# A change to a kernel

A Trainium2 kernel in Tile. Each change is traced through the code before it is run; then its result is given, and at the end why.

## The inputs

From the reference program:

~~~python
D_MODEL = 1024
BATCH = 1
SEQ = 256
DEPTH = 2
GRID_W = 64
HEAD_DIM = 128
ATTN_WIDTH = D_MODEL
N_HEADS = ATTN_WIDTH // HEAD_DIM
N_KV_HEADS = 2
GROUP = N_HEADS // N_KV_HEADS
KV_WIDTH = N_KV_HEADS * HEAD_DIM
Q_BLOCK = 128
ROPE_THETA = 10000.0
ROPE_HALF = HEAD_DIM // 2
POOL_WINDOWS = (2, 4, 8, 16)
N_POOL_GROUPS = 4
POOL_WIDTH = D_MODEL // 2
POOL_GROUP_DIM = POOL_WIDTH // N_POOL_GROUPS
IN_COLS = ATTN_WIDTH + 2 * KV_WIDTH + POOL_WIDTH + 2 * D_MODEL
N_PEER_HEADS = 8
PEER_QUERY_DIM = 512
SUBKEY_DIM = PEER_QUERY_DIM // 2
N_KEYS = 128
N_EXPERTS = N_KEYS * N_KEYS
PEER_TOPK = 16
TOKEN_BLOCK = 128
N_ADA = 6
EPS = 1e-6
DEPTH_2 = 4
N_MIXERS = 3
HEAD_DIM_2 = 64
ROT_DIM = HEAD_DIM_2 // 4
ROPE_THETA_2 = 500000.0
NORM_EPS = 1e-6
D_FF = 4 * D_MODEL
DIFF_HEADS = D_MODEL // (2 * HEAD_DIM_2)
DIFF_QK_WIDTH = DIFF_HEADS * 2 * HEAD_DIM_2
DIFF_V_DIM = 2 * HEAD_DIM_2
DIFF_IN = 2 * DIFF_QK_WIDTH + DIFF_HEADS * DIFF_V_DIM
DENSE_Q_BLOCK = 128
MOBA_TOPK = 3
def setup_inputs(seed=0):
    out = dict(first_inputs(seed))
    for name, value in second_inputs(seed + 1).items():
        if name != "x":
            out[name + "_2"] = value
    return out
def setup_inputs(seed=0):
    import zlib
    import numpy as np
    out = dict(_drawn_inputs(seed))
    spreads = {}
    factors = {'q_norm_w': 8.0,
     'k_norm_w': 8.0,
     'pool_scale': 2.972,
     'mlp_norm_g_2': 3.204,
     'diff_lam_q2_2': 4.059,
     'diff_subln_g_2': 3.852,
     'swa_b_in_2': 25.668,
     'swa_sinks_2': 18.377,
     'final_norm_g_2': 7.86}
    for name, (base, spread) in spreads.items():
        noise = np.random.default_rng([zlib.crc32(name.encode()), seed]).standard_normal(out[name].shape)
        drawn = base * np.exp(spread * noise) if base else spread * noise
        out[name] = __import__('jax').numpy.asarray(drawn.astype(out[name].dtype))
    for name, factor in factors.items():
        out[name] = (out[name] * factor).astype(out[name].dtype)
    return out
~~~

## The kernel

This version passes the check below. Parts that the changes do not touch are left out, as marked.

~~~python
import math
from contextlib import ExitStack
import numpy as np
import concourse.bass as bass
import concourse.tile as tile
from concourse import mybir
from concourse._compat import with_exitstack
from concourse.masks import make_identity
F32 = mybir.dt.float32
F32R = mybir.dt.float32r
BF16 = mybir.dt.bfloat16
I32 = mybir.dt.int32
# ... lines 13 to 17 left out
D = 1024
S = 256
NB = 2
# ... lines 21 to 29 left out
class Stream:
    def __init__(self, tc, raw, cut, bufs, ahead):
        self.tc, self.nc = tc, tc.nc
        self.raw, self.cut, self.bufs, self.ahead = raw, cut, bufs, ahead
        self.src, self.loaded, self.ready, self.pos = [], [], [], 0
# ... lines 35 to 38 left out
    def _load(self):
        r = self.raw.tile([128, 1024], F32, tag="raw", name="raw")
        self.nc.sync.dma_start(out=r, in_=self.src[len(self.loaded)][1])
        self.loaded.append(r)
    def _cut(self):
        nc = self.nc
        i = len(self.ready)
# ... lines 46 to 51 left out
        nc.vector.tensor_tensor(out=l, in0=r, in1=h.bitcast(F32), op=ALU.subtract)
        self.ready.append((h, l))
    def fill(self, ahead=None):
        while len(self.loaded) < min(len(self.src), self.pos + self.ahead + 2):
            self._load()
        while len(self.ready) < min(len(self.src), self.pos + (self.ahead if ahead is None else ahead)):
            self._cut()
    def get(self, key, ahead=None):
        self.fill(1 + (self.ahead if ahead is None else ahead))
        k, _ = self.src[self.pos]
        assert k == key, (k, key)
        out = self.ready[self.pos]
        self.ready[self.pos] = None
# ... lines 65 to 69 left out
def peer_transformer_kernel(ctx: ExitStack, tc: tile.TileContext, a: dict, out: bass.AP, upto=None):
    nc = tc.nc
    cst = ctx.enter_context(tc.tile_pool(name="cst", bufs=1))
# ... lines 73 to 84 left out
    def tr_ps(name="tr"):
        return pt.tile([128, 4, 128], F32, tag="tr", name=name)
# ... lines 87 to 89 left out
    for l in range(2):
# ... lines 91 to 99 left out
        W.plan("V", [a["expert_v"][l].rearrange("(i j) d -> j i d", j=128)[j] for j in range(128)])
# ... lines 101 to 103 left out
        to = tiles(f"{nm}_w_out_2", slot)
# ... lines 105 to 110 left out
    ident = cst.tile([128, 128], F32, name="ident")
    make_identity(nc, ident)
# ... lines 113 to 132 left out
    def cut2(hi, lo, src):
        nc.scalar.copy(hi, src)
        nc.vector.tensor_tensor(out=lo, in0=src, in1=hi.bitcast(F32), op=ALU.subtract)
# ... lines 136 to 141 left out
    class Sums:
        def __init__(self):
            self.ss = [sm.tile([128, 2], F32, tag=f"ss{b}", name=f"ss{b}") for b in range(NB)]
        def half(self, b, h):
            junk = act.tile([128, 512], BF16, tag="junk", name="junk", bufs=1)
            return nc.scalar.activation(out=junk, in_=X[:, b, h * 512:(h + 1) * 512], func=AF.Square,
                                        scale=D ** -0.5, accum_out=self.ss[b][:, h:h + 1])
# ... lines 149 to 155 left out
    class ModNorm:
# ... lines 157 to 160 left out
        def rows(self, dg2):
            self.t = {}
            for b in range(NB):
                r = self.sums.rstd(b)
                dg = dg2[b]
                nc.vector.tensor_scalar(out=dg, in0=ident, scalar1=r, scalar2=None, op0=ALU.mult)
# ... lines 167 to 173 left out
        def finish(self, A, B, xm2):
            xh = act.tile([128, 8, 256], F32R, tag="xh", name="xh")
            xl = act.tile([128, 8, 256], F32R, tag="xl", name="xl")
            for b in range(NB):
                bs = slice(b * 128, (b + 1) * 128)
                for q in range(2):
                    t, xm = self.t[b, q], xm2[q]
                    ks = slice(q * 4, q * 4 + 4)
                    on_act = (b, q) != (1, 0)
                    for j in range(4):
                        k = q * 4 + j
                        if on_act:
                            nc.scalar.activation(out=xm[:, j, :], in_=t[:, j, :], func=AF.Identity,
                                                 scale=A[:, k:k + 1], bias=B[:, k:k + 1])
# ... lines 188 to 190 left out
                    nc.vector.tensor_copy(xh[:, ks, bs], xm)
                    last = nc.vector.tensor_tensor(out=xl[:, ks, bs], in0=xm, in1=xh[:, ks, bs].bitcast(F32),
                                                       op=ALU.subtract)
            return xh, xl, last
    class Norm:
# ... lines 196 to 200 left out
        def half(self, b, h):
            self.sums.half(b, h)
            t = tr_ps()
            for j in range(4):
                k = h * 4 + j
                nc.tensor.transpose(t[:, j, :], X[:, b, k * 128:(k + 1) * 128], ident)
            bs = slice(b * 128, (b + 1) * 128)
            for j in range(4):
                k = h * 4 + j
                gk = self.g[:, k:k + 1]
                nc.scalar.activation(out=self.xh[:, k, bs], in_=t[:, j, :], func=AF.Copy, scale=gk)
                last = nc.vector.scalar_tensor_tensor(out=self.xl[:, k, bs], in0=t[:, j, :], scalar=gk,
                                                      in1=self.xh[:, k, bs].bitcast(F32),
                                                      op0=ALU.mult, op1=ALU.subtract)
# ... lines 215 to 217 left out
    def rows_gen(key, ngroups, ntiles, sh, sl, evac, hold=0, n0=0, lead=0):
        for n in range(n0, n0 + ngroups):
            pp = [mm_ps() for b in range(NB)]
            nk = ntiles * 2
            def part(b, i, t):
                h, l = t
                for j in range(2):
                    kc = 2 * i + j
                    bs = slice(b * 128, (b + 1) * 128)
                    js = slice(j * 512, (j + 1) * 512)
                    mm3(pp[b], sh[:, kc, bs], sl[:, kc, bs], h[:, js], l[:, js], kc == 0, kc == nk - 1)
# ... lines 229 to 251 left out
    def cols_out(key, ntiles, mh, ml, evac, nk=8):
        per = 1024 // (nk * 128)
        for n in range(ntiles):
# ... lines 255 to 257 left out
            for c in range(per):
                pc = p[:, c * 256:(c + 1) * 256]
                for k in range(nk):
                    s = slice(k * w + c * 128, k * w + c * 128 + 128)
# ... lines 262 to 275 left out
    def row_norm(sums, row, b):
        r = sums.rstd(b)
        for h in range(2):
            hs = slice(h * 512, (h + 1) * 512)
# ... lines 280 to 282 left out
    class Ada:
# ... lines 284 to 286 left out
        def steps(self, groups, acc_of, row_of=None):
            l = self.l
            for g in groups:
# ... lines 290 to 299 left out
                if g in (2, 5):
                    row = row_of()
                    nc.scalar.dma_start(out=row, in_=a["ada_b"][l:l + 1, g * D:(g + 1) * D].partition_broadcast(128))
                    for h in range(2):
                        hs = slice(h * 512, (h + 1) * 512)
# ... lines 305 to 308 left out
                else:
                    v = sm.tile([128, 8], F32, tag=f"col{g}", name=f"col{g}")
                    for h in range(2):
                        p = tr_ps()
                        for k in range(4):
                            kk = h * 4 + k
                            nc.tensor.transpose(p[:, k, :], acc[:, kk * 128:(kk + 1) * 128], ident)
# ... lines 316 to 319 left out
        def AB(self, first):
            sh, sc = self.col[first], self.col[first + 1]
            w = VN[f"nw{self.l}_{first}"]
            A = sm.tile([128, 8], F32, tag=f"A{first}", name=f"A{first}")
            nc.vector.scalar_tensor_tensor(out=A, in0=sc, scalar=1.0, in1=w, op0=ALU.add, op1=ALU.mult)
            return A, sh
    def drain(it):
        for _ in it:
            pass
    class Side:
        def __init__(self, it, total, tiles_):
            self.it, self.rate, self.acc = it, total / tiles_, 0.0
        def step(self):
            self.acc += self.rate
            while self.acc >= 1.0:
# ... lines 335 to 338 left out
    def transpose4(srcs, dst, eng="scalar"):
        t = tr_ps()
        n = len(srcs)
        for j, s_ in enumerate(srcs):
            nc.tensor.transpose(t[:, j, :], s_, ident)
        if eng == "scalar":
            nc.scalar.copy(dst, t[:, 0:n, :])
        else:
            nc.vector.tensor_copy(dst, t[:, 0:n, :])
    def mixer(l, nrm, ada):
        with ExitStack() as es:
            mx = es.enter_context(tc.tile_pool(name=f"mx{l}", bufs=1))
# ... lines 351 to 365 left out
            A, B = ada.AB(0)
            xh, xl, _ = nrm.finish(A, B, xm2())
# ... lines 368 to 382 left out
            qT = mx.tile([128, 8, 256], F32, tag="qT", name="qT")
# ... lines 384 to 387 left out
            def norm_rope(nm, p, nh, b, rdst):
# ... lines 389 to 391 left out
                sq = mx.tile([128, w], F32, tag="sq", name="sq", bufs=2)
                nc.scalar.activation(out=sq, in_=p, func=AF.Square)
                ss = sm.tile([128, nh], F32, tag="ssh", name="ssh")
                nc.vector.tensor_reduce(out=ss, in_=sq.rearrange("p (h d) -> p h d", h=nh), axis=AX.X, op=ALU.add)
                nc.gpsimd.tensor_scalar(out=ss, in0=ss, scalar1=1.0 / 128, scalar2=EPS, op0=ALU.mult, op1=ALU.add)
                rstd_of(rdst, ss, nh)
                m2 = sq
# ... lines 399 to 409 left out
            def ev_in(n, b, p):
                bs = slice(b * 128, (b + 1) * 128)
                if n == 0:
# ... lines 413 to 418 left out
                    transpose4([q[:, h * 128:(h + 1) * 128] for h in range(2)], kT[:, :, bs])
                elif n < 3:
                    h0 = (n - 1) * 4
                    q = norm_rope("q", p, 4, b, rq[b][:, h0:h0 + 4])
                    nc.gpsimd.tensor_scalar(out=rq[b][:, h0:h0 + 4], in0=rq[b][:, h0:h0 + 4],
                                            scalar1=128.0 ** -0.5, scalar2=None, op0=ALU.mult)
                    transpose4([q[:, h * 128:(h + 1) * 128] for h in range(4)], qT[:, h0:h0 + 4, bs])
# ... lines 426 to 429 left out
            def ev_gate(n, p):
                nc.scalar.activation(out=eg[:, n, :], in_=p[:, 0:256], func=AF.Tanh, scale=0.5)
# ... lines 432 to 434 left out
            oh = mx.tile([128, 8, 256], F32R, name="oh")
            ol = mx.tile([128, 8, 256], F32R, name="ol")
# ... lines 437 to 442 left out
            def pooling2(g):
# ... lines 444 to 446 left out
                nc.scalar.activation(out=ph[:, g, :], in_=p2[:, 0:256], func=AF.Copy, scale=sc)
                nc.vector.scalar_tensor_tensor(out=pl[:, g, :], in0=p2[:, 0:256], scalar=sc, in1=ph[:, g, :].bitcast(F32),
                                               op0=ALU.mult, op1=ALU.subtract)
            hd = {}
            def scores(hp):
                kv = hp // 2
                for b in range(NB):
                    s3 = mm_ps().rearrange("p (h k) -> p h k", h=2)
                    for i in range(2):
                        h = hp * 2 + i
                        nc.tensor.matmul(s3[:, i, :], qT[:, h, b * 128:(b + 1) * 128], kT[:, kv, :], start=True, stop=True)
# ... lines 458 to 463 left out
                    for i in range(2):
                        nc.scalar.activation(out=P[:, i, :], in_=s3[:, i, :], func=AF.Exp, scale=rr[:, i:i + 1],
# ... lines 466 to 470 left out
            def turn(hp):
                PT = mx.tile([128, 2, 2, 256], F32, tag="PT", name="PT", bufs=2)
                for b in range(NB):
                    P = hd.pop((hp, b))
                    t = tr_ps()
                    for i in range(2):
                        for kc in range(2):
                            nc.tensor.transpose(t[:, kc * 2 + i, :], P[:, i, kc * 128:(kc + 1) * 128], ident)
# ... lines 479 to 481 left out
            def values(hp):
                kv, PT = hp // 2, hd.pop(hp)
# ... lines 484 to 488 left out
                cut2(oh[:, hp * 2:hp * 2 + 2, :], ol[:, hp * 2:hp * 2 + 2, :], o3)
            def gate_tile(n):
                cols_out("gate", 1, xh, xl, lambda _, p: ev_gate(n, p))
# ... lines 492 to 510 left out
            assert n == 16
# ... lines 512 to 514 left out
            gh = mx.tile([128, 8, 256], F32R, tag="qT", name="gh")
# ... lines 516 to 524 left out
            def ev_ao(k, p):
# ... lines 526 to 529 left out
                nc.scalar.activation(out=gh[:, k, :], in_=t, func=AF.Copy, scale=0.5)
                nc.vector.scalar_tensor_tensor(out=gl[:, k, :], in0=t, scalar=0.5, in1=gh[:, k, :].bitcast(F32),
                                               op0=ALU.mult, op1=ALU.subtract)
            for i in range(4):
                cols_out("po", 1, ph, pl, lambda _, p, i=i: ev_po(i, p), nk=4)
                for c in range(2):
                    cols_out("ao", 1, oh, ol, lambda _, p, k=2 * i + c: ev_ao(k, p))
            while 2 not in ada.row:
# ... lines 538 to 540 left out
            for _ in range(4):
# ... lines 542 to 544 left out
            A, B = ada.AB(3)
# ... lines 546 to 549 left out
    def peer(l, xh, xl, ada, nxt_ada):
        with ExitStack() as es:
# ... lines 552 to 555 left out
            def carve(j0, j1):
                base = G[:, j0:j1, :].rearrange("p a b -> p (a b)")
                off = [0]
                def take(*dims, dt=F32):
                    n = math.prod(dims)
                    ap = base[:, off[0]:off[0] + n]
                    off[0] += n
                    assert off[0] <= (j1 - j0) * 256
# ... lines 564 to 596 left out
            def key_scores(hp):
                qt = qt2[hp % 2]
                if hp % 2 == 0:
                    sps["t"] = tr_ps("sps")
# ... lines 601 to 609 left out
            def ev_q(n, p):
# ... lines 611 to 616 left out
                if todo:
                    b, x = todo.pop(0)
# ... lines 619 to 621 left out
            def scatter(b, slot):
# ... lines 623 to 628 left out
                if slot % 16 == 0:
                    adds[b].append([])
# ... lines 631 to 636 left out
                adds[b][head].append(ins)
            def routing():
                while todo:
                    b, x = todo.pop(0)
                    top16(Ssc[b][:, x, :], val[b][:, x // 2, x % 2, :], idu[b][:, x // 2, x % 2, :])
                    yield
                for b in range(NB):
                    nc.vector.tensor_copy(idf[b], idu[b])
                    for h0 in (0, 4):
                        hs = slice(h0, h0 + 4)
                        for h in range(4):
                            nc.vector.tensor_tensor(out=cand[:, h], in0=val[b][:, h0 + h, 0, :, None].to_broadcast([128, 16, 16]),
                                                    in1=val[b][:, h0 + h, 1, None, :].to_broadcast([128, 16, 16]), op=ALU.add)
                            top16(cand[:, h].rearrange("p a b -> p (a b)"), ts[:, h, :], pos[:, h, :])
                            yield
                        gv = gate[:, b, h0 * 16:h0 * 16 + 64].rearrange("p (h k) -> p h k", h=4)
                        nc.vector.tensor_tensor(out=gv, in0=ts, in1=ts[:, :, 0:1].to_broadcast([128, 4, 16]), op=ALU.subtract)
# ... lines 654 to 672 left out
                        nc.vector.tensor_copy(cell[:, b, h0 * 16:h0 * 16 + 64].rearrange("p (h k) -> p h k", h=4), fin[0])
                        for s_ in range(64):
                            scatter(b, h0 * 16 + s_)
# ... lines 676 to 699 left out
            for j in range(128):
                if j == 80:
                    side.finish()
                def ev_u(_, p):
# ... lines 704 to 719 left out
            for j in range(128):
# ... lines 721 to 727 left out
                def part(b, h, h_, l_, vh, vl, j):
                    st_, hs = slice(b * 128, (b + 1) * 128), slice(h * 512, (h + 1) * 512)
# ... lines 730 to 738 left out
                t = W.get("V", min(2, 127 - j)) + (vh, vl, j)
# ... lines 740 to 743 left out
                else:
                    held.append(t)
# ... lines 746 to 749 left out
            for b in range(NB):
                for h in range(2):
                    part(b, h, *held[0])
                for h in range(2):
                    for t in held[1:]:
                        part(b, h, *t)
                    seen.append(add_x_row(b, h, acc[b][h], ada.row[5], nxt))
# ... lines 757 to 768 left out
    def tables2(pool):
# ... lines 770 to 784 left out
            ts_(out=dst, in0=dst, scalar1=-MAGIC, scalar2=None, op0=ALU.add)
        rnd(n, ang, 1.0 / (2 * math.pi))
        rnd(nh, n, 1.0 / 2048)
        ts_(out=nh, in0=nh, scalar1=2048.0, scalar2=None, op0=ALU.mult)
        nl = n
        nc.vector.tensor_tensor(out=nl, in0=n, in1=nh, op=ALU.subtract)
        r = ang
        for cpart in TWO_PI_PARTS:
            for nn in (nh, nl):
                ts_(out=t, in0=nn, scalar1=float(cpart), scalar2=None, op0=ALU.mult)
                nc.vector.tensor_tensor(out=r, in0=r, in1=t, op=ALU.subtract)
        C16 = cst.tile([128, 2, 16], F32, name="C16")
        S16 = cst.tile([128, 2, 16], F32, name="S16")
        LIM = 3.1415925
        ts_(out=t, in0=r, scalar1=math.pi / 2, scalar2=None, op0=ALU.add)
        ts_(out=nh, in0=t, scalar1=math.pi, scalar2=-2 * math.pi, op0=ALU.is_gt, op1=ALU.mult)
        nc.vector.tensor_tensor(out=t, in0=t, in1=nh, op=ALU.add)
        for src, dst in ((t, C16), (r, S16)):
            ts_(out=src, in0=src, scalar1=LIM, scalar2=-LIM, op0=ALU.min, op1=ALU.max)
            nc.scalar.activation(out=dst[:, :, 8:16], in_=src, func=AF.Sin)
        nc.vector.tensor_copy(C16[:, :, 0:8], C16[:, :, 8:16])
        ts_(out=S16[:, :, 0:8], in0=S16[:, :, 8:16], scalar1=-1.0, scalar2=None, op0=ALU.mult)
        return C16, S16
    def consts2(pool):
        idb = cst.tile([128, 128], BF16, name="idb")
        nc.vector.tensor_copy(idb, ident)
        zf = pool.tile([128, 256], F32, name="zf")
        nc.vector.memset(zf, 0.0)
        mf = pool.tile([128, 256], F32, name="mf")
        nc.gpsimd.affine_select(out=mf[:, 0:128], in_=zf[:, 0:128], pattern=[[1, 128]], base=0, channel_multiplier=-1,
                                compare_op=ALU.is_gt, fill=NEG)
        nc.gpsimd.affine_select(out=mf[:, 128:256], in_=zf[:, 128:256], pattern=[[-1, 128]], base=0, channel_multiplier=1,
                                compare_op=ALU.is_ge, fill=NEG)
        mb1 = cst.tile([128, 256], BF16, name="mb")
        nc.vector.tensor_copy(mb1, mf)
        mb = mb1[:, None, :].to_broadcast([128, 2, 256])
        lr = pool.tile([128, 2, 4, 64], F32, name="lr")
        nc.scalar.dma_start(out=lr, in_=a["lam"].partition_broadcast(128))
        pr = pool.tile([128, 2, 2, 64], F32, name="pr")
        nc.vector.tensor_tensor(out=pr, in0=lr[:, :, 0::2, :], in1=lr[:, :, 1::2, :], op=ALU.mult)
        sm_ = pool.tile([128, 2, 2], F32, name="lsum")
        nc.vector.tensor_reduce(out=sm_, in_=pr, axis=AX.X, op=ALU.add)
        nc.scalar.activation(out=sm_, in_=sm_, func=AF.Exp)
        nlam = cst.tile([128, 2], F32, name="nlam")
        for s_ in range(2):
            nc.vector.tensor_tensor(out=nlam[:, s_:s_ + 1], in0=sm_[:, s_, 1:2], in1=sm_[:, s_, 0:1], op=ALU.subtract)
            nc.vector.tensor_scalar(out=nlam[:, s_:s_ + 1], in0=nlam[:, s_:s_ + 1], scalar1=-DIFF_LI[s_], scalar2=None, op0=ALU.add)
        subg = cst.tile([128, 2], F32, name="subg")
        for s_ in range(2):
            nc.vector.tensor_scalar(out=subg[:, s_:s_ + 1], in0=VN[f"subg{s_}"], scalar1=1.0 - DIFF_LI[s_], scalar2=None, op0=ALU.mult)
        return idb, mb, nlam, subg
    def rope2(t3, b, C16, S16, pool, nm):
        n = t3.shape[1]
        m = pool.tile([128, n, 16], F32, tag="rm", name="rm", bufs=2)
        nc.vector.tensor_tensor(out=m[:, :, 0:8], in0=t3[:, :, 8:16], in1=S16[:, b, None, 0:8].to_broadcast([128, n, 8]), op=ALU.mult)
        nc.vector.tensor_tensor(out=m[:, :, 8:16], in0=t3[:, :, 0:8], in1=S16[:, b, None, 8:16].to_broadcast([128, n, 8]), op=ALU.mult)
        nc.vector.tensor_tensor(out=t3[:, :, 0:16], in0=t3[:, :, 0:16], in1=C16[:, b, None, :].to_broadcast([128, n, 16]), op=ALU.mult)
        nc.vector.tensor_tensor(out=t3[:, :, 0:16], in0=t3[:, :, 0:16], in1=m, op=ALU.add)
    def attn2(i, nrm, C16, S16, idb, mb, nlam, subg, nxt):
        kind = i % 3
        slot = i // 3
        xh, xl, rs = nrm.finish()
        with ExitStack() as es:
            mx = es.enter_context(tc.tile_pool(name=f"at{i}", bufs=1))
            r8 = []
            for b in range(NB):
                r_ = sm.tile([128, 1], F32, tag=f"r8{b}", name=f"r8{b}")
                last_r8 = nc.gpsimd.tensor_scalar(out=r_, in0=rs[b], scalar1=0.125, scalar2=None, op0=ALU.mult)
                r8.append(r_)
            qT = mx.tile([128, 8, 256], F32, name="qT")
            nkp = 2 if kind == 2 else 8
            kT = mx.tile([128, nkp, 2, 256], F32, name="kT")
            after(nc.gpsimd.memset(kT[0:64, :, 1, :], 0.0), last_r8)
            nc.gpsimd.memset(kT[64:128, :, 0, :], 0.0)
            V = mx.tile([128, 2, 1024], F32, name="V")
            oh = mx.tile([128, 8, 256], F32R, name="oh")
            ol = mx.tile([128, 8, 256], F32R, name="ol")
            if kind == 2:
                brow = mx.tile([128, 1280], F32, name="brow")
                nc.scalar.dma_start(out=brow, in_=a["swa_b_in"].partition_broadcast(128))
# ... lines 865 to 870 stand in the diff
                for j, s_ in enumerate(srcs):
                    nc.tensor.transpose(t[:, j, :], s_, ident)
                nc.scalar.copy(kT[0:64, g0:g0 + n, 0, bs], t[0:64, 0:n, :])
                nc.scalar.copy(kT[64:128, g0:g0 + n, 1, bs], t[64:128, 0:n, :])
            def qk_half(p, b, which, g, sc):
                bs = slice(b * 128, (b + 1) * 128)
                t = mx.tile([128, 512], F32, tag="qk", name="qk", bufs=3)
                if kind == 2:
                    nc.vector.scalar_tensor_tensor(out=t, in0=p, scalar=sc, in1=brow[:, g * 512:(g + 1) * 512],
                                                   op0=ALU.mult, op1=ALU.add)
                else:
                    nc.scalar.activation(out=t, in_=p, func=AF.Copy, scale=sc)
# ... lines 883 to 891 stand in the diff
                    h, l = W.get("qkv")
                    for b in range(NB):
                        for c in range(4):
                            kc = ti * 4 + c
                            bs = slice(b * 128, (b + 1) * 128)
                            cs = slice(c * 256, (c + 1) * 256)
                            mm3(pk[b][:, 0:256], xh[:, kc, bs], xl[:, kc, bs], h[:, cs], l[:, cs], kc == 0, kc == 7)
                for b in range(NB):
                    bs = slice(b * 128, (b + 1) * 128)
                    t = mx.tile([128, 256], F32, tag="kvt", name="kvt", bufs=2)
                    nc.vector.scalar_tensor_tensor(out=t, in0=pk[b][:, 0:256], scalar=rs[b], in1=brow[:, 1024:1280],
                                                   op0=ALU.mult, op1=ALU.add)
                    nc.scalar.copy(V[:, b, 0:128], t[:, 128:256])
                    rope2(t[:, 0:128].rearrange("p (m d) -> p m d", d=64), b, C16, S16, mx, "k")
                    kd = mx.tile([128, 2, 2, 64], F32, tag="kd", name="kd", bufs=2)
                    nc.vector.tensor_copy(kd, t[:, 0:128].rearrange("p (m d) -> p m d", d=64)[:, :, None, :].to_broadcast([128, 2, 2, 64]))
                    put_k([kd[:, c].rearrange("p a d -> p (a d)") for c in range(2)], 0, bs)
# ... lines 909 to 915 stand in the diff
                    if w == 0:
                        qk_half(p, b, "k", g, rs[b])
                    elif w == 1:
                        qk_half(p, b, "q", g, r8[b])
# ... lines 920 to 928 stand in the diff
                    po[n] = [mm_ps() for b in range(NB)]
                t = W.get("o")
                for b in range(NB):
                    for j in range(2):
                        kc, bs, js = 2 * i + j, slice(b * 128, (b + 1) * 128), slice(j * 512, (j + 1) * 512)
# ... lines 934 to 940 stand in the diff
                    next(fill)
                elif d < fills + 3 and values_done[0] >= 2 * (d - fills) + 2:
                    o_part(0, d - fills)
# ... lines 944 to 949 stand in the diff
                own = kind == 2 and b == 1
                nk = 256 if b == 1 else 128
                sp = mm_ps()
                s3 = sp[:, 0:2 * nk].rearrange("p (m k) -> p m k", m=2)
                kidx = h // 4 if kind == 2 else h
                nc.tensor.matmul(s3, qT[:, h, b * 128:(b + 1) * 128], kT[:, kidx, :, 0:nk], start=True, stop=False)
                if own:
                    nc.tensor.matmul(s3, idb, mb, start=False, stop=True)
                else:
                    nc.tensor.matmul(s3[:, :, nk - 128:nk], idb, mb[:, :, 128:256], start=False, stop=True)
                nm = sm.tile([128, 2], F32, tag="nm", name="nm", bufs=4)
                nc.vector.tensor_reduce(out=nm, in_=s3, axis=AX.X, op=ALU.max, negate=True)
                if kind == 2:
                    nc.vector.scalar_tensor_tensor(out=nm, in0=sink[:, 2 * h:2 * h + 2], scalar=-1.0, in1=nm, op0=ALU.mult, op1=ALU.min)
                P = mx.tile([128, 2, 256], F32, tag="P", name="P", bufs=6)
                su = sm.tile([128, 2], F32, tag="su", name="su", bufs=6)
                for c in range(2):
                    nc.scalar.activation(out=P[:, c, 0:nk], in_=s3[:, c, :], func=AF.Exp, bias=nm[:, c:c + 1],
                                         accum_out=su[:, c:c + 1])
                if kind == 2:
                    es_ = sm.tile([128, 2], F32, tag="es", name="es", bufs=4)
                    nc.vector.tensor_tensor(out=es_, in0=sink[:, 2 * h:2 * h + 2], in1=nm, op=ALU.add)
                    nc.scalar.activation(out=es_, in_=es_, func=AF.Exp)
                    nc.vector.tensor_tensor(out=su, in0=su, in1=es_, op=ALU.add)
                nc.vector.reciprocal(su, su)
                return P, su, nk
            hd = {}
            def soft(h):
                for b in range(NB):
                    P, su, nk = probs(h, b)
                    if kind == 0:
                        nc.vector.tensor_tensor(out=su[:, 1:2], in0=su[:, 1:2], in1=nlam[:, slot:slot + 1], op=ALU.mult)
                        nc.vector.tensor_scalar(out=P[:, 1, 0:nk], in0=P[:, 1, 0:nk], scalar1=su[:, 1:2], scalar2=None, op0=ALU.mult)
                        nc.vector.scalar_tensor_tensor(out=P[:, 0, 0:nk], in0=P[:, 0, 0:nk], scalar=su[:, 0:1], in1=P[:, 1, 0:nk],
                                                       op0=ALU.mult, op1=ALU.add)
                    else:
                        for c in range(2):
                            nc.vector.tensor_scalar(out=P[:, c, 0:nk], in0=P[:, c, 0:nk], scalar1=su[:, c:c + 1], scalar2=None, op0=ALU.mult)
                    hd[h, b] = P, nk
            def turn(h):
                if kind == 0:
                    PT = mx.tile([128, 3, 128], F32, tag="PT", name="PT", bufs=3)
                    t = tr_ps()
                    P0, P1 = hd.pop((h, 0))[0], hd.pop((h, 1))[0]
                    for c, (P, kc) in enumerate(((P0, 0), (P1, 0), (P1, 1))):
                        nc.tensor.transpose(t[:, c, :], P[:, 0, kc * 128:(kc + 1) * 128], ident)
                    nc.vector.tensor_copy(PT, t[:, 0:3, :])
                else:
                    PT = mx.tile([128, 2, 2, 256], F32, tag="PT", name="PT", bufs=3)
                    for b in range(NB):
                        P, nk = hd.pop((h, b))
                        t = tr_ps()
                        for kc in range(nk // 128):
                            for c in range(2):
                                nc.tensor.transpose(t[:, kc * 2 + c, :], P[:, c, kc * 128:(kc + 1) * 128], ident)
                        for kc in range(nk // 128):
                            nc.vector.tensor_copy(PT[:, kc, :, b * 128:(b + 1) * 128], t[:, kc * 2:kc * 2 + 2, :])
                hd[h] = PT
            pair = {}
            def values(h):
                PT = hd.pop(h)
                if kind == 0:
                    hh = h % 2
                    if hh == 0:
                        pair["p"] = mm_ps("ops")
                    vs = slice(h * 128, (h + 1) * 128)
                    o0, o1 = (pair["p"][:, c * 256 + hh * 128:c * 256 + hh * 128 + 128] for c in range(2))
                    nc.tensor.matmul(o0, PT[:, 0, :], V[:, 0, vs], start=True, stop=True)
                    nc.tensor.matmul(o1, PT[:, 1, :], V[:, 0, vs], start=True, stop=False)
                    nc.tensor.matmul(o1, PT[:, 2, :], V[:, 1, vs], start=False, stop=True)
                    if hh == 1:
                        subnorm(h - 1, pair["p"])
                else:
                    op_ = mm_ps("op")
                    for c in range(2):
                        m = 2 * h + c
                        vs = slice((m // 8) * 64, (m // 8) * 64 + 64) if kind == 2 else slice(m * 64, m * 64 + 64)
                        nc.tensor.matmul(op_[64 * c:64 * c + 64, 0:256], V[:, 0, vs], PT[:, 0, c, :], start=True, stop=False)
                        nc.tensor.matmul(op_[64 * c:64 * c + 64, 128:256], V[:, 1, vs], PT[:, 1, c, 128:256], start=False, stop=True)
                    cut2(oh[:, h, :], ol[:, h, :], op_[:, 0:256])
            def subnorm(h0, p):
                g_ = subg[:, slot:slot + 1]
                p4 = p.rearrange("p (g d) -> p g d", g=4)
                sq = mx.tile([128, 4, 128], F32, tag="sq", name="sq", bufs=2)
                nc.scalar.activation(out=sq, in_=p4, func=AF.Square)
                ss = sm.tile([128, 4], F32, tag="ss4", name="ss4")
                nc.vector.tensor_reduce(out=ss, in_=sq, axis=AX.X, op=ALU.add)
                nc.gpsimd.tensor_scalar(out=ss, in0=ss, scalar1=1.0 / 128, scalar2=EPS, op0=ALU.mult, op1=ALU.add)
# ... lines 1038 to 1052 stand in the diff
            turning = stages.index(("S", 4))
            for k, (what, h) in enumerate(stages):
                least = need["S", 4]
                if k <= turning:
                    want = least * (k + 1) / (turning + 1)
                else:
# ... lines 1059 to 1072 stand in the diff
    def mlp(i, nrm, nxt):
        xh, xl, rs = nrm.finish()
        with ExitStack() as es:
            mx = es.enter_context(tc.tile_pool(name=f"ml{i}", bufs=1))
            ah = mx.tile([128, 32, 256], F32R, name="ah")
            al = mx.tile([128, 32, 256], F32R, name="al")
            r2 = []
            for b in range(NB):
                r_ = sm.tile([128, 1], F32, tag=f"r8{b}", name=f"r8{b}")
                nc.gpsimd.tensor_tensor(out=r_, in0=rs[b], in1=rs[b], op=ALU.mult)
                r2.append(r_)
            def ev(n, p):
                t = mx.tile([128, 256], F32, tag="u", name="u", bufs=3)
                nc.scalar.activation(out=t, in_=p[:, 0:256], func=AF.Relu)
                nc.scalar.activation(out=t, in_=t, func=AF.Square)
                nc.vector.tensor_copy(ah[:, n, :], t)
                nc.vector.tensor_tensor(out=al[:, n, :], in0=t, in1=ah[:, n, :].bitcast(F32), op=ALU.subtract)
            cols_out("up", 32, xh, xl, ev)
            rows_out("down", 2, 16, ah, al, lambda n, b, p: add_x(b, n, p, nxt, scalar=r2[b]), hold=3)
    c2 = {}
    ada = [Ada(0), Ada(1)]
    nrm = ModNorm()
    for b in range(NB):
        for h in range(2):
            nrm.half(b, h)
    def dump():
        for b in range(NB):
            nc.sync.dma_start(out=out[0, b * 128:(b + 1) * 128, :], in_=X[:, b, :])
    for l in range(2):
        xh, xl = mixer(l, nrm, ada[l])
        if upto == ("mixer", l):
            return dump()
        nrm = peer(l, xh, xl, ada[l], ada[1] if l == 0 else None)
        if upto == ("peer", l):
            return dump()
    with ExitStack() as es:
        p2 = es.enter_context(tc.tile_pool(name="p2", bufs=1))
        nxt = nrm
        for i in range(4):
            nmlp = Norm(VN[f"mg{i}"])
            attn2(i, nxt, *c2["rope"], *c2["rest"], nmlp)
            if upto == ("attn2", i):
                return dump()
            nxt = Norm(VN[f"ag{i + 1}"]) if i < 3 else Sums()
            mlp(i, nmlp, nxt)
            if upto == ("mlp", i):
                return dump()
            if i == 2:
                row = p2.tile([128, D], F32, name="row")
                nc.scalar.dma_start(out=row, in_=a["final_norm_g"].partition_broadcast(128))
        for b in range(NB):
            for h in row_norm(nxt, row, b):
                hs = slice(h * 512, (h + 1) * 512)
                nc.sync.dma_start(out=out[0, b * 128:(b + 1) * 128, hs], in_=X[:, b, hs])
def _two_pi_parts():
    x, parts = 2 * math.pi, []
    for _ in range(3):
        m, e = math.frexp(x)
        p = math.ldexp(math.floor(m * 4096), e - 12)
        parts.append(p)
        x -= p
    parts.append(x)
    return parts
TWO_PI_PARTS = _two_pi_parts()
VEC_LAYOUT = ([("c", 8), ("ada_b0", 48), ("ada_b1", 48)]
              + [(f"nw{l}_{f}", 8) for l in range(2) for f in (0, 3)]
              + [("pscale0", 4), ("pscale1", 4), ("inv2", 8), ("subg0", 1), ("subg1", 1)]
              + [(f"ag{i}", 8) for i in range(4)] + [(f"mg{i}", 8) for i in range(4)])
def _rows(w):
    import numpy as np
    *o, K, N = w.shape
    t = w.reshape(*o, K // 256, 2, 128, N // 512, 512)
    n = len(o)
    t = t.transpose(*range(n), n + 3, n, n + 2, n + 1, n + 4)
    return np.ascontiguousarray(t).reshape(*o, -1, 128, 1024)
def _cols(w):
    import numpy as np
    *o, K, N = w.shape
    kc = K // 128
    wd = 1024 // kc
# ... lines 1153 to 1178 left out
def _layout(inp):
# ... lines 1180 to 1233 left out
    o["vec"] = np.concatenate([v[nm] for nm, _ in VEC_LAYOUT], axis=1)
# ... lines 1235 to 1251 left out
~~~

## The check

Each version is built for the chip and then run in the instruction-level simulator with its race detector on. The run must end, and the outputs must be finite and agree with the reference within bounds. A version can fail by a data race, a semaphore race, a deadlock, NaN or inf, wrong values, a read of memory that it has not written, or a refusal by the build. The simulator fills memory that was never written with NaN and refuses most reads of bytes that still belong to an earlier tile. Tile gives a tile its slot at its first write; tiles of one tag take their slots in the order in which the code first writes them, while other ready work may be reordered; a deadlock over slots is found when the kernel is built.

## Change 1, to the kernel above

~~~diff
--- before.py
+++ after.py
@@ -865,6 +865,12 @@
                 nc.gpsimd.tensor_scalar(out=brow[:, 0:1024], in0=brow[:, 0:1024], scalar1=0.125, scalar2=None, op0=ALU.mult)
                 sink = mx.tile([128, 16], F32, name="sink")
                 nc.scalar.dma_start(out=sink, in_=a["swa_sinks"].partition_broadcast(128))
+            done, at, off = [0], [0], []
+            def put_off(fn):
+                off.append((done[0], at[0], fn))
+            def flush(everything=False):
+                while off and (everything or off[0][0] < done[0] or off[0][1] + 2 <= at[0]):
+                    off.pop(0)[2]()
             def put_k(srcs, g0, bs):
                 t = tr_ps()
                 n = len(srcs)
@@ -883,9 +889,9 @@
                 rope2(t.rearrange("p (m d) -> p m d", d=64), b, C16, S16, mx, which)
                 srcs = [t[:, c * 128:(c + 1) * 128] for c in range(4)]
                 if which == "q":
-                    transpose4(srcs, qT[:, g * 4:g * 4 + 4, bs])
+                    put_off(lambda: transpose4(srcs, qT[:, g * 4:g * 4 + 4, bs]))
                 else:
-                    put_k(srcs, g * 4, bs)
+                    put_off(lambda: put_k(srcs, g * 4, bs))
             if kind == 2:
                 pk = [mm_ps() for b in range(NB)]
                 for ti in range(2):
@@ -909,7 +915,7 @@
                 def ev(n, b, p):
                     qk_half(p, b, "q", n, r8[b])
                 first, fill = 4, rows_gen("qkv", 2, 4, xh, xl, ev)
-                fills, need = 4, {("S", 4): 4}
+                fills, need = 4, {("S", 0): 1, ("S", 4): 5}
             else:
                 def ev(n, b, p):
                     g, w = divmod(n, 3)
@@ -920,9 +926,12 @@
                     else:
                         nc.scalar.activation(out=V[:, b, g * 512:(g + 1) * 512], in_=p, func=AF.Copy, scale=rs[b])
                 first, fill = 8, rows_gen("qkv", 6, 4, xh, xl, ev, lead=3)
-                fills, need = 16, {("V", 0): 4, ("S", 4): 12, ("V", 4): 16}
-            for _ in range(first):
+                fills, need = 16, {("S", 0): 1, ("V", 0): 4, ("S", 4): 13, ("V", 4): 16}
+            for k in range(first):
+                done[0] = k - first
                 next(fill)
+                done[0] += 1
+                flush()
             po = {}
             def o_part(n, i):
                 if i == 0:
@@ -934,7 +943,6 @@
                         mm3(po[n][b], oh[:, kc, bs], ol[:, kc, bs], t[0][:, js], t[1][:, js], kc == 0, kc == 7)
                     if i == 3:
                         add_x(b, n, po[n][b], nxt)
-            done = [0]
             def filler():
                 d = done[0]
                 if d < fills:
@@ -944,6 +952,7 @@
                 else:
                     return False
                 done[0] += 1
+                flush()
                 return True
             values_done = [0]
             def probs(h, b):
@@ -1038,15 +1047,17 @@
                 rr = sm.tile([128, 4], F32, tag="rr4", name="rr4")
                 rstd_of(rr, ss, 4)
                 nc.vector.tensor_tensor(out=sq, in0=p4, in1=rr[:, :, None].to_broadcast([128, 4, 128]), op=ALU.mult)
-                t = tr_ps()
-                for c in range(4):
-                    nc.tensor.transpose(t[:, c, :], sq[:, c, :], ident)
-                for b in range(NB):
-                    bs, gs = slice(b * 128, (b + 1) * 128), slice(2 * b, 2 * b + 2)
-                    oh_, ol_ = (o_[:, h0:h0 + 2, bs] for o_ in (oh, ol))
-                    nc.scalar.activation(out=oh_, in_=t[:, gs, :], func=AF.Copy, scale=g_)
-                    nc.vector.scalar_tensor_tensor(out=ol_, in0=t[:, gs, :], scalar=g_, in1=oh_.bitcast(F32),
-                                                   op0=ALU.mult, op1=ALU.subtract)
+                def turned():
+                    t = tr_ps()
+                    for c in range(4):
+                        nc.tensor.transpose(t[:, c, :], sq[:, c, :], ident)
+                    for b in range(NB):
+                        bs, gs = slice(b * 128, (b + 1) * 128), slice(2 * b, 2 * b + 2)
+                        oh_, ol_ = (o_[:, h0:h0 + 2, bs] for o_ in (oh, ol))
+                        nc.scalar.activation(out=oh_, in_=t[:, gs, :], func=AF.Copy, scale=g_)
+                        nc.vector.scalar_tensor_tensor(out=ol_, in0=t[:, gs, :], scalar=g_, in1=oh_.bitcast(F32),
+                                                       op0=ALU.mult, op1=ALU.subtract)
+                put_off(turned)
             stages = [("S", 0), ("S", 1)]
             for h in range(8):
                 stages += [("T", h)] + ([("S", h + 2)] if h < 6 else []) + [("V", h)]
@@ -1059,14 +1070,18 @@
                     want = least + (fills + 3 - least) * (k - turning) / (len(stages) - 1 - turning)
                 while done[0] < max(want, need.get((what, h), 0)) and filler():
                     pass
+                at[0] = k
+                flush()
                 {"S": soft, "T": turn, "V": values}[what](h)
                 if what == "V":
                     values_done[0] += 1
             while filler():
                 pass
             assert done[0] == fills + 3
-            for i in range(3):
-                o_part(1, i)
+            o_part(1, 0)
+            flush(True)
+            o_part(1, 1)
+            o_part(1, 2)
             for n in range(2):
                 o_part(n, 3)
             drain(fill)
~~~

### Trace

1. The diff, hunk by hunk.
 - Hunk 1 adds `done`, `at`, `off`, `put_off` and `flush`. These are Python lists and functions that decide the order in which instructions are written.
 - Hunk 2 makes `transpose4` into `qT` and `put_k` into `kT` deferred calls. They touch tag `qk` (bufs=3) and the PSUM tag `tr`.
 - Hunk 3, for kind 2, sets `need` to `{("S", 0): 1, ("S", 4): 5}` with fills still 4.
 - Hunk 4, for kinds 0 and 1, sets `need` to S0:1, V0:4, S4:13, V4:16 with fills 16. The opening loop now sets `done` to `k - first`, calls `next(fill)`, increments and flushes.
 - Hunk 5 removes the later `done = [0]`.
 - Hunk 6 adds `flush()` in `filler` after `done[0] += 1`.
 - Hunk 7 defers the end of `subnorm` as `turned`: tag `tr`, a read of `sq`, and writes of `oh` and `ol`.
 - Hunk 8 adds `at[0] = k; flush()` after the filler loop of each stage. At the tail it splits the `o_part(1, i)` calls around `flush(True)`.

2. Closures. Do the lambdas bind late to changed values? `srcs`, `g`, `bs` and `which` are locals of one `qk_half` call and are not rebound after the lambda is made. In `subnorm`, `sq`, `h0` and `g_` are likewise locals of one call. Inside `turned`, `bs`, `gs`, `oh_` and `ol_` are its own locals. This closes.

3. Counter in the opening loop. With first=8 the trips set done to -8, -7, ..., -1. An entry put in trip k carries k-8, and after `done[0] += 1` the test `off[0][0] < done[0]` is true, so the entry leaves at once. The last trip has k=7: the entry carries -1, done becomes 0, and it is flushed. For kind 2 with first=4 the last entry also carries -1 and leaves at 0. So done is 0 when the stages begin, as it was before. In `filler` an entry put by `next(fill)` at d leaves when done is d+1. The middle of `rows_gen` is left out. If it evacuates inside the last tile's `next`, the q and k writes still come before that filler call ends, and if it evacuates in the following one, S0:1 and, for kinds 0 and 1, S4:13 cover it.

4. Slots of `qk`. At most a few entries can be queued within one `next(fill)`, since each call's entries are flushed at its end. A group has two evacuations, b=0 and b=1, so at most two `qk` tiles wait for their transposes against three slots. This closes.

5. Kind 2, S4 with need 5. Stages by index: S0 0, S1 1, T0 2, S2 3, V0 4, T1 5, S3 6, V1 7, T2 8, S4 9, V2 10, T3 11, S5 12, V3 13, T4 14, S6 15, V4 16, T5 17, S7 18, V5 19, T6 20, V6 21, T7 22, V7 23. The length is 24 and turning is 9. At k=8 want is 5*9/10 = 4.5, so filler is called at d=4, which is `o_part(0, 0)`. It needs `values_done[0] >= 2`, and V0 and V1 are done. Kinds 1 and 2 write `oh` directly with `cut2(oh[:, h, :], ...)` in `values`, so `oh[:, 0:2]` is already written. This closes.

6. Kind 0, which is attn2 with i=0: is `turned` always written before the `o_part` that reads its columns? The condition for `o_part(0, i)` is `values_done[0] >= 2 * (d - fills) + 2`. It counts calls of `values`, but the write of `oh` now happens only when `turned` leaves `off`. In `filler`, `o_part(0, d - fills)` is called before `done[0] += 1` and `flush()`. In the stage loop the filler calls come before `at[0] = k` and `flush()`. So the margin has to come from earlier flushes, and the schedule must be run.

7. The schedule for kind 0: least = 13, fills = 16, want = 13 + 6*(k-9)/14 for k above 9.
 - k=0: want is 1.3, done goes to 2. k=9: want is 13, done 13.
 - k=10: 13.43, done 14. k=12: 14.29, done 15. k=13 (V3): 14.71, done stays 15; the `turned` of pair 1 is put with (15, 13).
 - k=14: 15.14, `next(fill)`, done 16, and flush writes pair 1.
 - k=16 (V4): 16.0 and need 16, done 16.
 - k=17: 16.43, filler at d=16 calls `o_part(0, 0)`, which reads `oh[:, 0]` and `oh[:, 1]`. Pair 0 was put at k=7 and flushed when done rose at k=8 (want 11.7, done from 11 to 12). Done is 17.
 - k=18: 16.86, no call.
 - k=19 (V5): 17.29, filler at d=17 calls `o_part(0, 1)`; `oh[:, 2:4]` was written at k=14. Done is 18. Then `values(5)` calls `subnorm(4, ...)`, and `put_off(turned)` stores (18, 19). `values_done` becomes 6.

8. From k=20 on.
 - k=20 (T6): want is 17.71, no filler. `at[0]` is 20. Flush tests 18 < 18, false, and 19+2 <= 20, false. The entry stays.
 - k=21 (V6): want is 13 + 72/14 = 18.14, above 18, so filler is called. d=18 is not below 16; 18 < 19 holds; `values_done[0] >= 2 * 2 + 2` is 6 >= 6 and holds. `o_part(0, 2)` is called while `at[0]` is still 20 and the entry (18, 19) is still in `off`.
 - In it `kc = 2 * i + j` is 4 and 5, and `mm3(po[n][b], oh[:, kc, bs], ol[:, kc, bs], ...)` reads `oh[:, 4]`, `oh[:, 5]` and the same of `ol` for both b.
 - Only afterwards does `done` become 19 and `flush()` write `oh_ = oh[:, 4:6, bs]`.

9. Does anything else write those columns first? In kind 0 the only writer of `oh` and `ol` in the printed lines is `turned`, with h0 = 0, 2, 4, 6. For h0=4 it comes after the reads. Tile takes dependencies from the order in which accesses are written, so it sees the matmul as the earlier reader and orders the later write behind it. No semaphore puts the write first. The slot itself exists, since pairs 0 and 1 have written parts of `oh`. Columns 4 and 5 hold either never-written bytes or bytes of a tile from an earlier pool.

10. The remaining places. At the tail, `o_part(1, 0)` reads pair 0, `flush(True)` writes the rest, and parts 1 and 2 and both `o_part(n, 3)` follow; that order is sound. `sq` has bufs=2: at most one `turned` waits while the next pair comes three or more stages later, so it leaves by `off[0][1] + 2 <= at[0]`. PSUM tag `tr` is taken inside `turned`, so no bank is held while it waits.

11. Weighing. Queues, slots, closures and the tail close. One fault is certain on every schedule, because it lies in the written order: in the first kind 0 layer `o_part(0, 2)` reads `oh` and `ol` columns 4 and 5 before `turned` for heads 4 and 5 writes them. That is a read of unwritten memory or of an earlier tile's bytes. NaN in the output would only be its later effect. The forecast is a refused read at that matmul.

Verdict before the run: it reads memory that it has not written, or goes out of bounds (chance of passing: 3 in 100).

### Result

The version read memory that it had not written, or went out of bounds.

~~~text
RuntimeError: Attempt to read data for sbuf tensor oh_22446 (id: 2474) accessed memory that's potentially conflicting with
  - G_13372 (line 553, id: 1563)
~~~

## Trying a fix

Step 8 found this: `o_part(0, 2)` reads columns 4 and 5 before `turned` writes them. The message's `oh_22446` (id 2474) is that `oh`; `G_13372` (line 553, id 1563) is the earlier tile in those bytes. Flushing before every `o_part(0, ...)` cures it on any schedule.

~~~diff
--- before.py
+++ after.py
@@ -949,4 +949,5 @@
                     next(fill)
                 elif d < fills + 3 and values_done[0] >= 2 * (d - fills) + 2:
+                    flush(True)
                     o_part(0, d - fills)
                 else:
~~~

The guard `values_done[0] >= 2 * (d - fills) + 2` ensures that the needed pair's `turned` is already queued, and `flush(True)` now writes it before the matmuls. At k=21 it follows V5 by two stages, so the delay remains. Only one entry waits there, so `tr` and `sq` gain no demand. The tail already flushes before part 1. The remaining risk is a fault hidden in left-out lines of `rows_gen`. Chance of passing: 91 in 100.

The patched version passed the check.

The run confirms that flushing before `o_part(0, d - fills)` removes the refused read, within the simulator; the patched version was not run on a chip. It is a cure: `turned` is written before the matmuls that read its columns, in both kind 0 layers. It gives up only the rest of the deferral at that call, none of the queue. Moving `at[0] = k` and `flush()` above the filler loop would also serve on this schedule, since 19 + 2 <= 21.

## Why change 1 failed

The rule that decides is the check's: most reads of bytes that still belong to an earlier tile are refused, as this matmul's is. Before the change `subnorm` wrote `oh` and `ol` at once, so the finished `values` call of a pair's second head also meant a written pair, and the guard on `values_done` was true.

A chip (not run) would be harmed: the program's order puts the read first, so leftover bytes enter the projection.

The trace in hindsight. The forecast was right, and by the right cause. Steps 7 and 8 decided it, by running the kind 0 schedule. Step 10 is false where it says of the waiting `turned` "so it leaves by `off[0][1] + 2 <= at[0]`". In the failing version none of the four does: pair 0 leaves at k=8 and pair 1 at k=14 by the `done` test, pair 2 inside the filler call at k=21 once `done` is 19, and the last, stored as (19, 23), by `flush(True)`. The conclusion about `sq` survives, and in the patched version too, where pair 2 leaves just before the read. The result settles step 9's alternative of "never-written bytes or bytes of a tile from an earlier pool": it was the second. Step 6 is too narrow where it calls kind 0 "attn2 with i=0": `kind = i % 3` over `range(4)` makes i=3 kind 0 as well, with the same schedule. Steps 3 and 4 leaned on the left-out middle of `rows_gen`.

To carry over. When a change defers writes behind a queue, find every counter that licenses a reader and check that it advances when the write is emitted, not when it is queued, or that the entry which the reader needs has left the queue before the reader is called; then step the schedule through each point where the reader is called before the flush.
